# mLSTM chunk loop: order of the tensor engine's key and query steps, and of the vector engine's state updates, output low halves and gated numerators

A Trainium2 kernel in raw Bass, reviewed for correctness before it was run.

## The reference

~~~python
import jax, jax.numpy as jnp
from jax import lax
import numpy as np
D_MODEL = 1024
BATCH = 1
SEQ = 1024
DEPTH = 2
DEC_BATCH = 1
DEC_SEQ = 32
PAST_LEN = 128
CHUNK = 64
N_EVEN = (DEPTH + 1) // 2
N_ODD = DEPTH // 2
PLE_DIM = 256
NORM_EPS = 1e-6
NEG_INF = -1e30
CONV_W = 4
A_WIDTH = D_MODEL // 2
A_BLOCKS = 8
A_BLK = A_WIDTH // A_BLOCKS
RG_C = 8.0
B_HEADS = 8
B_KV_HEADS = 2
B_HEAD_DIM = 64
B_GROUPS = B_HEADS // B_KV_HEADS
B_Q = B_HEADS * B_HEAD_DIM
B_KV = B_KV_HEADS * B_HEAD_DIM
WINDOW = 128
WIN_CHUNKS = WINDOW // CHUNK
L0_IN = 2 * A_WIDTH + B_Q + 2 * B_KV
L0_MIX = A_WIDTH + B_Q
C_WIDTH = D_MODEL
C_HEADS = 4
C_HEAD_DIM = C_WIDTH // C_HEADS
C_QK_BLK = 4
L1_IN = 3 * C_WIDTH + 2 * C_HEADS
D_FF = ((8 * D_MODEL + 3 * 256 - 1) // (3 * 256)) * 256
kernel_name = 'hybrid_streaming_rglru_swa_mlstm_step'
def _rmsnorm(x, g):
    x32 = x.astype(jnp.float32)
    y = x32 * lax.rsqrt(jnp.mean(x32 * x32, axis=-1, keepdims=True) + NORM_EPS)
    return (y * g.astype(jnp.float32)).astype(x.dtype)
def _causal_conv(u, buf, w, b):
    t = u.shape[1]
    full = jnp.concatenate([buf.astype(u.dtype), u], axis=1)
    out = b + w[0] * full[:, 0:t]
    for j in range(1, CONV_W):
        out = out + w[j] * full[:, j:j + t]
    return out, full[:, t:]
def _block_diag(x, w):
    nb, bs, _ = w.shape
    xb = x.reshape(x.shape[:-1] + (nb, bs))
    return jnp.einsum('ntgi,gij->ntgj', xb, w).reshape(x.shape)
def _rglru(u, h0, w_r, b_r, w_i, b_i, lam):
    u32 = u.astype(jnp.float32)
    r = jax.nn.sigmoid(_block_diag(u32, w_r) + b_r)
    i = jax.nn.sigmoid(_block_diag(u32, w_i) + b_i)
    log_a = -RG_C * r * jax.nn.softplus(-lam.astype(jnp.float32))
    a = jnp.exp(log_a)
    bx = jnp.sqrt(-jnp.expm1(2.0 * log_a)) * (i * u32)
    bx = bx.at[:, 0].add(a[:, 0] * h0.astype(jnp.float32))
    def comb(left, right):
        a1, b1 = left
        a2, b2 = right
        return a1 * a2, a2 * b1 + b2
    _, h = lax.associative_scan(comb, (a, bx), axis=1)
    return h, h[:, -1]
def _alibi_slopes():
    s = 2.0 ** (-8.0 * jnp.arange(1, B_HEADS + 1, dtype=jnp.float32) / B_HEADS)
    return s.reshape(B_KV_HEADS, B_GROUPS)
def _band(a):
    nc = a.shape[1]
    parts = [jnp.pad(a, ((0, 0), (j, 0), (0, 0), (0, 0), (0, 0)))[:, :nc] for j in range(WIN_CHUNKS, -1, -1)]
    return jnp.concatenate(parts, axis=2)
def _band_bias(nc, slopes):
    c = jnp.arange(nc)[:, None]
    qpos = c * CHUNK + jnp.arange(CHUNK)[None, :]
    back = jnp.repeat(jnp.arange(WIN_CHUNKS, -1, -1), CHUNK)
    kchunk = c - back[None, :]
    kpos = kchunk * CHUNK + jnp.tile(jnp.arange(CHUNK), WIN_CHUNKS + 1)[None, :]
    dist = jnp.abs(qpos[:, :, None] - kpos[:, None, :]).astype(jnp.float32)
    bias = -slopes[None, :, :, None, None] * dist[:, None, None, :, :]
    return jnp.where((kchunk >= 0)[:, None, None, None, :], bias, NEG_INF)
def _attend(q, k, v, bias, sinks):
    s = jnp.einsum('...qkgd,...skd->...kgqs', q.astype(jnp.float32), k.astype(jnp.float32))
    s = s * (B_HEAD_DIM ** -0.5) + bias
    sink = jnp.broadcast_to(sinks.astype(jnp.float32)[:, :, None, None], s.shape[:-1] + (1,))
    p = jax.nn.softmax(jnp.concatenate([s, sink], axis=-1), axis=-1)[..., :-1]
    return jnp.einsum('...kgqs,...skd->...qkgd', p, v.astype(jnp.float32))
def _mix_ab(xn, conv0, h0, cache_k, cache_v, w_in, conv_w, conv_b, w_r, b_r, w_i, b_i, lam, sinks, w_out):
    n_b, t, _ = xn.shape
    proj = xn @ w_in
    g, u, q, k, v = jnp.split(proj, [A_WIDTH, 2 * A_WIDTH, 2 * A_WIDTH + B_Q, 2 * A_WIDTH + B_Q + B_KV], axis=-1)
    uc, new_conv = _causal_conv(u, conv0, conv_w, conv_b)
    hs, h_last = _rglru(uc, h0, w_r, b_r, w_i, b_i, lam)
    y_a = (hs * jax.nn.gelu(g.astype(jnp.float32))).astype(xn.dtype)
    qh = q.reshape(n_b, t, B_KV_HEADS, B_GROUPS, B_HEAD_DIM)
    kh = k.reshape(n_b, t, B_KV_HEADS, B_HEAD_DIM)
    vh = v.reshape(n_b, t, B_KV_HEADS, B_HEAD_DIM)
    slopes = _alibi_slopes()
    sk = sinks.reshape(B_KV_HEADS, B_GROUPS)
    if cache_k is None:
        nc = t // CHUNK
        qb = qh.reshape(n_b, nc, CHUNK, B_KV_HEADS, B_GROUPS, B_HEAD_DIM)
        kb = _band(kh.reshape(n_b, nc, CHUNK, B_KV_HEADS, B_HEAD_DIM))
        vb = _band(vh.reshape(n_b, nc, CHUNK, B_KV_HEADS, B_HEAD_DIM))
        o = _attend(qb, kb, vb, _band_bias(nc, slopes), sk).reshape(n_b, t, B_Q)
        rows = min(WINDOW, t)
        new_k, new_v = kh[:, t - rows:], vh[:, t - rows:]
    else:
        w_rows = cache_k.shape[1]
        kf = jnp.concatenate([cache_k.astype(kh.dtype), kh], axis=1)
        vf = jnp.concatenate([cache_v.astype(vh.dtype), vh], axis=1)
        qpos = PAST_LEN + jnp.arange(t)
        kpos = PAST_LEN - w_rows + jnp.arange(w_rows + t)
        dist = jnp.abs(qpos[:, None] - kpos[None, :]).astype(jnp.float32)
        bias = -slopes[:, :, None, None] * dist[None, None]
        o = _attend(qh, kf, vf, bias, sk).reshape(n_b, t, B_Q)
        new_k, new_v = kh, vh
    y = jnp.concatenate([y_a, o.astype(xn.dtype)], axis=-1) @ w_out
    return y, new_conv, h_last, new_k, new_v
def _mlstm_chunk(carry, xs):
    c_m, n_m, m = carry
    q, k, v, ig, lf = xs
    l = q.shape[1]
    f_cum = jnp.cumsum(lf, axis=1).transpose(0, 2, 1)
    igh = ig.transpose(0, 2, 1)
    causal = jnp.tril(jnp.ones((l, l), dtype=bool))
    dlog = jnp.where(causal, f_cum[..., :, None] - f_cum[..., None, :] + igh[..., None, :], -jnp.inf)
    inter = f_cum + m[..., None]
    m_t = jnp.maximum(inter, dlog.max(axis=-1))
    dw = jnp.exp(dlog - m_t[..., None])
    s = jnp.einsum('nthd,nshd->nhts', q, k) * dw
    w_prev = jnp.exp(inter - m_t)
    num = jnp.einsum('nhts,nshd->nthd', s, v) + w_prev.transpose(0, 2, 1)[..., None] * jnp.einsum('nthd,nhde->nthe', q, c_m)
    den = s.sum(axis=-1) + w_prev * jnp.einsum('nthd,nhd->nht', q, n_m)
    norm = jnp.maximum(jnp.abs(den), jnp.exp(-m_t))
    h = num / norm.transpose(0, 2, 1)[..., None]
    f_last = f_cum[..., -1]
    wlog = f_last[..., None] - f_cum + igh
    m_new = jnp.maximum(f_last + m, wlog.max(axis=-1))
    ws = jnp.exp(wlog - m_new[..., None])
    decay = jnp.exp(f_last + m - m_new)
    c_new = decay[..., None, None] * c_m + jnp.einsum('nhs,nshd,nshe->nhde', ws, k, v)
    n_new = decay[..., None] * n_m + jnp.einsum('nhs,nshd->nhd', ws, k)
    return (c_new, n_new, m_new), h
def _mix_c(xn, conv0, c0, n0, m0, w_in, b_gate, conv_w, conv_b, w_q, w_k, norm_g, w_out):
    n_b, t, _ = xn.shape
    proj = xn @ w_in
    u, v, o, gates = jnp.split(proj, [C_WIDTH, 2 * C_WIDTH, 3 * C_WIDTH], axis=-1)
    gates = gates.astype(jnp.float32) + b_gate.astype(jnp.float32)
    ig = gates[..., :C_HEADS]
    lf = jax.nn.log_sigmoid(gates[..., C_HEADS:])
    uc, new_conv = _causal_conv(u, conv0, conv_w, conv_b)
    uc = jax.nn.silu(uc.astype(jnp.float32))
    hshape = (n_b, t, C_HEADS, C_HEAD_DIM)
    q = _block_diag(uc, w_q).reshape(hshape)
    k = _block_diag(uc, w_k).reshape(hshape) * (C_HEAD_DIM ** -0.5)
    vv = v.astype(jnp.float32).reshape(hshape)
    l = min(t, CHUNK)
    nc = t // l
    def blocks(a):
        return jnp.moveaxis(a.reshape((n_b, nc, l) + a.shape[2:]), 1, 0)
    state0 = (c0.astype(jnp.float32), n0.astype(jnp.float32), m0.astype(jnp.float32))
    (c1, n1, m1), hs = lax.scan(_mlstm_chunk, state0, (blocks(q), blocks(k), blocks(vv), blocks(ig), blocks(lf)))
    h = jnp.moveaxis(hs, 0, 1).reshape(hshape)
    h = jax.nn.sigmoid(o.astype(jnp.float32)).reshape(hshape) * h
    mu = jnp.mean(h, axis=-1, keepdims=True)
    var = jnp.mean(jnp.square(h - mu), axis=-1, keepdims=True)
    h = ((h - mu) * lax.rsqrt(var + NORM_EPS)).reshape(n_b, t, C_WIDTH) * norm_g.astype(jnp.float32)
    y = h.astype(xn.dtype) @ w_out
    return y, new_conv, c1, n1, m1
def _swiglu(x, w_in, w_out):
    gate, up = jnp.split(x @ w_in, 2, axis=-1)
    return (jax.nn.silu(gate) * up) @ w_out
def _trunk(x, p, cache, w):
    n_b = x.shape[0]
    h = x
    a_conv, a_h, b_k, b_v, c_conv, c_c, c_n, c_m = [], [], [], [], [], [], [], []
    for li in range(DEPTH):
        j = li // 2
        hn = _rmsnorm(h, w['norm_mix_g'][li])
        if li % 2 == 0:
            if cache is None:
                conv0 = jnp.zeros((n_b, CONV_W - 1, A_WIDTH), x.dtype)
                h0 = jnp.zeros((n_b, A_WIDTH), jnp.float32)
                ck, cv = None, None
            else:
                conv0, h0 = cache['a_conv'][j], cache['a_h'][j]
                ck, cv = cache['b_k'][j], cache['b_v'][j]
            y, s_conv, s_h, s_k, s_v = _mix_ab(hn, conv0, h0, ck, cv, w['ab_w_in'][j], w['ab_conv_w'][j], w['ab_conv_b'][j], w['ab_w_r'][j], w['ab_b_r'][j], w['ab_w_i'][j], w['ab_b_i'][j], w['ab_lambda'][j], w['ab_sinks'][j], w['ab_w_out'][j])
            a_conv.append(s_conv)
            a_h.append(s_h)
            b_k.append(s_k)
            b_v.append(s_v)
        else:
            if cache is None:
                conv0 = jnp.zeros((n_b, CONV_W - 1, C_WIDTH), x.dtype)
                c0 = jnp.zeros((n_b, C_HEADS, C_HEAD_DIM, C_HEAD_DIM), jnp.float32)
                n0 = jnp.zeros((n_b, C_HEADS, C_HEAD_DIM), jnp.float32)
                m0 = jnp.zeros((n_b, C_HEADS), jnp.float32)
            else:
                conv0, c0, n0, m0 = cache['c_conv'][j], cache['c_C'][j], cache['c_n'][j], cache['c_m'][j]
            y, s_conv, s_c, s_n, s_m = _mix_c(hn, conv0, c0, n0, m0, w['c_w_in'][j], w['c_b_gate'][j], w['c_conv_w'][j], w['c_conv_b'][j], w['c_w_q'][j], w['c_w_k'][j], w['c_norm_g'][j], w['c_w_out'][j])
            c_conv.append(s_conv)
            c_c.append(s_c)
            c_n.append(s_n)
            c_m.append(s_m)
        h = h + y
        h = h + _swiglu(_rmsnorm(h, w['norm_ffn_g'][li]), w['ffn_w_in'][li], w['ffn_w_out'][li])
        h = h + jax.nn.sigmoid(h @ w['ple_w_gate'][li]) * (p[li] @ w['ple_w_proj'][li])
    y_out = _rmsnorm(h, w['final_g'])
    return (y_out, jnp.stack(a_conv), jnp.stack(a_h), jnp.stack(b_k), jnp.stack(b_v), jnp.stack(c_conv), jnp.stack(c_c), jnp.stack(c_n), jnp.stack(c_m))
def setup_inputs(seed: int = 0) -> dict:
    key = jax.random.key(seed)
    ks = iter(jax.random.split(key, 48))
    def nrm(shape, scale):
        return jax.random.normal(next(ks), shape, jnp.float32) * scale
    win_rows = min(WINDOW, PAST_LEN)
    u = jax.random.uniform(next(ks), (N_EVEN, A_WIDTH), jnp.float32, minval=0.9, maxval=0.999)
    s = u ** (1.0 / RG_C)
    lam = jnp.log(s) - jnp.log1p(-s)
    b_gate = jnp.concatenate([nrm((N_ODD, C_HEADS), 0.1), jnp.linspace(3.0, 6.0, C_HEADS)[None, :] + nrm((N_ODD, C_HEADS), 0.1)], axis=-1)
    return {
        'x_prompt': nrm((BATCH, SEQ, D_MODEL), 1.0),
        'x_sample': nrm((DEC_BATCH, DEC_SEQ, D_MODEL), 1.0),
        'cache_a_conv': nrm((N_EVEN, DEC_BATCH, CONV_W - 1, A_WIDTH), 1.0),
        'state_a_h': nrm((N_EVEN, DEC_BATCH, A_WIDTH), 0.5),
        'cache_b_k': nrm((N_EVEN, DEC_BATCH, win_rows, B_KV_HEADS, B_HEAD_DIM), 1.0),
        'cache_b_v': nrm((N_EVEN, DEC_BATCH, win_rows, B_KV_HEADS, B_HEAD_DIM), 1.0),
        'cache_c_conv': nrm((N_ODD, DEC_BATCH, CONV_W - 1, C_WIDTH), 1.0),
        'state_c_C': nrm((N_ODD, DEC_BATCH, C_HEADS, C_HEAD_DIM, C_HEAD_DIM), 0.1),
        'state_c_n': nrm((N_ODD, DEC_BATCH, C_HEADS, C_HEAD_DIM), 0.1),
        'state_c_m': nrm((N_ODD, DEC_BATCH, C_HEADS), 0.5),
        'p_prompt': nrm((DEPTH, BATCH, SEQ, PLE_DIM), 1.0),
        'p_sample': nrm((DEPTH, DEC_BATCH, DEC_SEQ, PLE_DIM), 1.0),
        'norm_mix_g': 1.0 + nrm((DEPTH, D_MODEL), 0.01),
        'norm_ffn_g': 1.0 + nrm((DEPTH, D_MODEL), 0.01),
        'final_g': 1.0 + nrm((D_MODEL,), 0.01),
        'ab_w_in': nrm((N_EVEN, D_MODEL, L0_IN), D_MODEL ** -0.5),
        'ab_conv_w': nrm((N_EVEN, CONV_W, A_WIDTH), CONV_W ** -0.5),
        'ab_conv_b': nrm((N_EVEN, A_WIDTH), 0.01),
        'ab_w_r': nrm((N_EVEN, A_BLOCKS, A_BLK, A_BLK), A_BLK ** -0.5),
        'ab_b_r': nrm((N_EVEN, A_WIDTH), 0.1),
        'ab_w_i': nrm((N_EVEN, A_BLOCKS, A_BLK, A_BLK), A_BLK ** -0.5),
        'ab_b_i': nrm((N_EVEN, A_WIDTH), 0.1),
        'ab_lambda': lam,
        'ab_sinks': nrm((N_EVEN, B_HEADS), 0.5),
        'ab_w_out': nrm((N_EVEN, L0_MIX, D_MODEL), L0_MIX ** -0.5),
        'c_w_in': nrm((N_ODD, D_MODEL, L1_IN), D_MODEL ** -0.5),
        'c_b_gate': b_gate,
        'c_conv_w': nrm((N_ODD, CONV_W, C_WIDTH), CONV_W ** -0.5),
        'c_conv_b': nrm((N_ODD, C_WIDTH), 0.01),
        'c_w_q': nrm((N_ODD, C_WIDTH // C_QK_BLK, C_QK_BLK, C_QK_BLK), C_QK_BLK ** -0.5),
        'c_w_k': nrm((N_ODD, C_WIDTH // C_QK_BLK, C_QK_BLK, C_QK_BLK), C_QK_BLK ** -0.5),
        'c_norm_g': 1.0 + nrm((N_ODD, C_WIDTH), 0.01),
        'c_w_out': nrm((N_ODD, C_WIDTH, D_MODEL), C_WIDTH ** -0.5),
        'ffn_w_in': nrm((DEPTH, D_MODEL, 2 * D_FF), D_MODEL ** -0.5),
        'ffn_w_out': nrm((DEPTH, D_FF, D_MODEL), D_FF ** -0.5),
        'ple_w_proj': nrm((DEPTH, PLE_DIM, D_MODEL), PLE_DIM ** -0.5),
        'ple_w_gate': nrm((DEPTH, D_MODEL, D_MODEL), D_MODEL ** -0.5),
    }
def reference(x_prompt, x_sample, cache_a_conv, state_a_h, cache_b_k, cache_b_v, cache_c_conv, state_c_C, state_c_n, state_c_m, p_prompt, p_sample, norm_mix_g, norm_ffn_g, final_g, ab_w_in, ab_conv_w, ab_conv_b, ab_w_r, ab_b_r, ab_w_i, ab_b_i, ab_lambda, ab_sinks, ab_w_out, c_w_in, c_b_gate, c_conv_w, c_conv_b, c_w_q, c_w_k, c_norm_g, c_w_out, ffn_w_in, ffn_w_out, ple_w_proj, ple_w_gate):
    w = dict(norm_mix_g=norm_mix_g, norm_ffn_g=norm_ffn_g, final_g=final_g, ab_w_in=ab_w_in, ab_conv_w=ab_conv_w, ab_conv_b=ab_conv_b, ab_w_r=ab_w_r, ab_b_r=ab_b_r, ab_w_i=ab_w_i, ab_b_i=ab_b_i, ab_lambda=ab_lambda, ab_sinks=ab_sinks, ab_w_out=ab_w_out, c_w_in=c_w_in, c_b_gate=c_b_gate, c_conv_w=c_conv_w, c_conv_b=c_conv_b, c_w_q=c_w_q, c_w_k=c_w_k, c_norm_g=c_norm_g, c_w_out=c_w_out, ffn_w_in=ffn_w_in, ffn_w_out=ffn_w_out, ple_w_proj=ple_w_proj, ple_w_gate=ple_w_gate)
    (y_prompt, pa_conv, pa_h, pb_k, pb_v, pc_conv, pc_C, pc_n, pc_m) = _trunk(x_prompt, p_prompt, None, w)
    cache = dict(a_conv=cache_a_conv, a_h=state_a_h, b_k=cache_b_k, b_v=cache_b_v, c_conv=cache_c_conv, c_C=state_c_C, c_n=state_c_n, c_m=state_c_m)
    (y_sample, sa_conv, sa_h, sb_k, sb_v, sc_conv, sc_C, sc_n, sc_m) = _trunk(x_sample, p_sample, cache, w)
    return (y_prompt, y_sample, pa_conv, pa_h, pb_k, pb_v, pc_conv, pc_C, pc_n, pc_m, sa_conv, sa_h, sb_k, sb_v, sc_conv, sc_C, sc_n, sc_m)
_drawn_inputs = setup_inputs
def setup_inputs(seed=0):
    import zlib
    import numpy as np
    out = dict(_drawn_inputs(seed))
    spreads = {}
    factors = {'norm_mix_g': 2.767,
     'norm_ffn_g': 4.786,
     'final_g': 32.905,
     'ab_sinks': 32.312,
     'c_conv_b': 2.822,
     'c_norm_g': 64.0,
     'state_c_n': 8.0,
     'state_c_m': 7.332}
    for name, (base, spread) in spreads.items():
        noise = np.random.default_rng([zlib.crc32(name.encode()), seed]).standard_normal(out[name].shape)
        drawn = base * np.exp(spread * noise) if base else spread * noise
        out[name] = __import__('jax').numpy.asarray(drawn.astype(out[name].dtype))
    for name, factor in factors.items():
        out[name] = (out[name] * factor).astype(out[name].dtype)
    return out
~~~

## The kernel before

This version passed the check below.

Parts that the change does not touch are left out, as marked.

~~~python
from contextlib import ExitStack
import numpy as np
import concourse.bass as bass
from concourse import mybir
F32 = mybir.dt.float32
F32R = mybir.dt.float32r
ALU = mybir.AluOpType
ACT = mybir.ActivationFunctionType
AX = mybir.AxisListType
ds = bass.ds
P = 128
D = 1024
KT = D // P
TP, TS = 1024, 32
TOK = TP + TS
NT = 3
TW = TOK // NT
LAST = TP - 2 * TW
EPS = 1e-6
NEG = -1e30
AT = 4
UA = 3 + TP + 3 + TS
CA = UA - 3
SA = TP + 3
HD = 64
SLOTS = 11
NQ = 9
CH = 9
H = 4
HC = 256
UC = 3 + TP + 3 + P
CC = UC - 3
F_TILES = 22
FCH = F_TILES // 2
SLOPE = [2.0 ** -(h + 1) for h in range(8)]
# ... lines 36 to 47 left out
NBLK = B1_PLE + B_PLE
NW = 4
NRAW = 2
VEC = {}
# ... lines 52 to 57 left out
NVEC = (_at + 7) // 8 * 8
# ... lines 59 to 70 left out
def build(nc, I, O):
    with ExitStack() as ctx:
# ... lines 73 to 75 left out
        def sem(name):
            return ctx.enter_context(nc.semaphore(name))
# ... lines 78 to 80 left out
        XP = KT * TOK + 96
# ... lines 82 to 163 left out
        ps = ctx.enter_context(nc.psum_tensor("ps", [P, 8, 512], F32))
        def bank(b, n=TW):
            return ps[:, b, 0:n]
        xsave = nc.dram_tensor("xsave", [P, KT, TOK], F32, kind="Internal").ap()
        vod = nc.dram_tensor("vod", [CH, P, 2 * D], F32, kind="Internal").ap()
# ... lines 169 to 172 left out
        ACT_HIGH = [b for b0 in (B0_FFN, B1_GATE, B1_FFN) for b in (b0, b0 + 1)]
# ... lines 174 to 279 left out
        ch_ready = sem("ch_ready")
        cl_ready = sem("cl_ready")
        c_zero = sem("c_zero")
        c0_in = sem("c0_in")
        across_done = sem("across_done")
        block = ctx.enter_context(nc.Block())
        TAKEN = [CH - 1] + list(range(CH - 1))
# ... lines 287 to 298 left out
        TAIL = {"out0": by_tile + last_half}
# ... lines 300 to 302 left out
        SKIP = {"out0": 8, "gate0": 0, "out1": 0, "gate1": 0}
        PHASE = {1: "out0", 2: "gate0", 3: "out1", 4: "gate1"}
# ... lines 305 to 310 left out
        FILL = {0: (3,), 2: (4,), 3: (5,), 4: (6,), 6: (7,), 9: (8,), 10: (9,), 11: (10,), 12: (11,),
# ... lines 312 to 323 left out
        def q_filled(n):
            last = (q_cols(n)[0] + q_cols(n)[1] - 1) // TW
            return 4 * last
        def tail_sums(ni):
            return (sqsum_o, sqb_o) if ni % 2 else (sqsum, sqb_g)
# ... lines 329 to 344 left out
        XLN = {n: KT * NT * j for j, n in enumerate(("mix0", "ffn0", "ple0", "mix1", "ffn1", "ple1"))}
        DA = 24
        def hilo(pe, out, whi, wlo, mhi, mlo, first, last):
            pe.matmul(out, whi, mhi, start=first, stop=False)
            pe.matmul(out, whi, mlo, start=False, stop=False)
            return pe.matmul(out, wlo, mhi, start=False, stop=last)
        @block.sync
        def _(sp):
# ... lines 353 to 366 left out
        def _(pool):
# ... lines 368 to 371 left out
            pool.memset(seeds[:, 4:5], 0.0).then_inc(silu_done, 2)
            for j, s_ in enumerate((rt_ready, rstd_ready, ss_done, xt_ready, xl_ready, cl_ready, num_read, cup_read,
                                    hb_ready, htr_done, ple_added)):
                pool.memset(seeds[:, 8 + j:9 + j], 0.0).then_inc(s_, 1)
# ... lines 376 to 403 left out
        def _(pe):
# ... lines 405 to 414 left out
            def tail_phase(phase, b0, ni, xl_at=None, last_chunk=None):
                for u, (j, tt) in enumerate(TAIL[phase]):
                    if u < SKIP[phase]:
                        continue
                    if last_chunk is not None and u == 2:
                        pe.wait_ge(cl_ready, 1 + 2 * (CH - 1))
                        transpose_h(last_chunk)
                    if last_chunk is not None and u == 4:
                        pe.wait_ge(cl_ready, 1 + 2 * CH)
                    pe.wait_ge(raw_free, split_count(b0 + j))
                    pe.wait_ge(acc_free, tail_free(phase, u) - 6)
                    slot = (b0 + j) % NW
                    for k in range(KT):
                        if xl_at is not None and j == 0:
                            pe.wait_ge(xl_ready, 1 + xl_at + KT * tt + k + 1)
                        mm = hilo(pe, bank(tail_bank(phase, u)), wh[:, slot, k, :], wl[:, slot, k, :],
# ... lines 431 to 433 left out
                    first = 18 if ni < 4 else 17
                    if ni != 2 and u in (first, first + 4):
                        norm_sum(ni, (u - first) // 4)
            def dense(slot, b, free, bank0, xl_at=None):
                pe.wait_ge(raw_free, split_count(b))
                for tt in range(NT):
                    pe.wait_ge(acc_free, free + tt + 1)
                    for k in range(KT):
                        if xl_at is not None:
                            pe.wait_ge(xl_ready, 1 + xl_at + KT * tt + k + 1)
                        mm = hilo(pe, bank((bank0 + tt) % 6), wh[:, slot, k, :], wl[:, slot, k, :],
# ... lines 445 to 516 left out
            def outputs(h):
# ... lines 518 to 521 left out
                if h >= 1:
                    pe.wait_ge(o_read, h)
                if kvh == 0 and n >= 1:
                    pe.wait_ge(oh_ready, n)
                    if n - 1 in LOW_O:
# ... lines 527 to 561 left out
            def ffn(layer, b0):
                xl_at = XLN[f"ffn{layer}"]
                c0 = FCH * layer
                def up(cx, b, slot0, first=False):
                    for f in range(2):
                        pe.wait_ge(raw_free, split_count(b + 2 * f + 1))
                        for tt in range(NT):
                            pair = 6 * cx + 3 * f + tt
                            if first and f == 0:
                                out = f"out{layer}"
                                last = max(u for u in range(18, 24) if tail_bank(out, u) in (2 * tt, 2 * tt + 1))
                                pe.wait_ge(acc_free, tail_free(out, last))
                                if tt == 1:
                                    norm_sum(1 + 2 * layer, NT - 1)
                            if not (first and f == 0):
                                pe.wait_ge(pair_read, pair - 2)
                            if not first and f == 0:
                                pe.wait_ge(down_added, DA + 24 * (cx - 2) + 18 + 2 * tt)
                            for w in range(2):
                                slot = (slot0 + 2 * f + w) % NW
                                for k in range(KT):
                                    if first and f == 0 and w == 0:
                                        pe.wait_ge(xl_ready, 1 + xl_at + KT * tt + k + 1)
                                    mm = hilo(pe, bank(2 * tt + w), wh[:, slot, k, :], wl[:, slot, k, :],
# ... lines 586 to 640 left out
                pe.wait_ge(raw_free, split_count(B0_IN + p))
                slot = (B0_IN + p) % NW
                for k in range(KT):
                    if p == 0:
                        pe.wait_ge(xl_ready, 1 + XLN["mix0"] + KT * tt + k + 1)
                    mm = hilo(pe, bank((OFF["in0"] + u) % 6), wh[:, slot, k, :], wl[:, slot, k, :],
                              xh[:, k, tt * TW:(tt + 1) * TW], xl[:, k, tt * TW:(tt + 1) * TW],
                              k == 0, k == KT - 1)
                mm.then_inc(acc_done if tt < NT - 1 else block_done, 1)
                if u in (3, 6, 9):
                    norm_sum(0, (3, 6, 9).index(u))
                if u == 12:
                    pe.wait_ge(m0_in, 16 * 5)
                if u in (12, 14, 17):
                    lru_gates((12, 14, 17).index(u))
                if u == 20:
                    transpose_v()
                if u == 23:
                    pe.wait_ge(v_ready, 3)
                    lru_gates(3)
            attention()
            pe.wait_ge(mix_low, LOW_O[NQ - 1])
            tail_phase("out0", B0_OUT, 1)
            ffn(0, B0_FFN)
            ple(0, B0_PLE)
            dense(B1_GATE % NW, B1_GATE, FREE0["g1"] - 6, OFF["g1"], XLN["mix1"])
            for tt in range(NT):
                norm_sum(2, tt)
            dense_loop("u1", B1_U, KT)
            def rows_to_columns():
                pe.wait_ge(rows_ready, 1)
                pe.wait_ge(c_in, 16 * 4)
                for cc in range(CH):
                    for q in range(4):
                        r = (0, 5, 4, 1)[q]
                        pe.transpose(ps[:, 6, (cc * 4 + q) * 4:(cc * 4 + q + 1) * 4],
                                     rows[:, r, cc * P:(cc + 1) * P], ident[0:4, 0:4])
                for h in range(H):
                    mm = pe.matmul(ps[:, 6, 256 + CH * h:256 + CH * (h + 1)], sel[:, h, :], rsmall[:, 32:32 + CH],
                                   start=True, stop=True)
                for cc in range(CH):
                    n = P if cc < CH - 1 else TS
                    mm = pe.transpose(ps[0:n, 6, 320 + 4 * cc:324 + 4 * cc], rstd[0:4, cc * P:cc * P + n], ident[0:4, 0:4])
                mm.then_inc(cols_done, 1)
            for half in range(2):
                for i in range(0, 2):
                    for pr in range(2):
                        slot = (2 * pr + B1_VO) % NW
                        pair = 4 * half + 2 * i + pr
                        b = B1_VO + 2 * pair
                        pe.wait_ge(raw_free, split_count(b + 1))
                        for j in range(CH):
                            if pair == 0 and j == 3:
                                rows_to_columns()
                            u = CH * pr + j
                            pe.wait_ge(acc_free, FREE0["vo1"] - 6 + 9 * pair + j + 1)
                            for k in range(KT):
                                mh = xh_flat[:, k * TOK + j * P:k * TOK + (j + 1) * P]
                                ml = xl_flat[:, k * TOK + j * P:k * TOK + (j + 1) * P]
                                out = ps[:, (u + OFF["vo1"]) % 6, 0:2 * P]
                                mm = hilo(pe, out, mh, ml, wh[:, slot:slot + 2, k, :], wl[:, slot:slot + 2, k, :],
                                          k == 0, k == KT - 1)
                            if j < CH - 1:
                                mm.then_inc(acc_done, 1)
                            else:
                                mm.then_inc(block_done, 2)
            def front(n):
                ucol = TP + 3 if n == 0 else TAKEN[n] * P
                pe.wait_ge(num_read, 1 + 4 * n)
                def project(w, b0):
                    for h in range(H):
                        cols_h = slice(h * P, (h + 1) * P)
                        for half in range(2):
                            rows_h = slice(64 * half, 64 * half + 64)
                            for f in range(2):
                                at_p = 64 * (half ^ f)
                                mm = pe.matmul(ps[at_p:at_p + 64, b0 + half, cols_h], cbd[rows_h, w, 2 * h + f, rows_h],
                                               uu[rows_h, 2 * h + f, ds(ucol, P)], start=True, stop=True)
                    mm.then_inc(qk_done, 1)
                project(1, 2)
                pe.wait_ge(cup_read, 1 + 8 * n)
                for h in range(H):
                    mm = pe.matmul(ps[:, 4, h * P:(h + 1) * P], sel[:, h, :], arow[:, ds(TAKEN[n] * P, P)],
                                   start=True, stop=True)
                mm.then_inc(ab_done, 1)
                if n >= 2:
                    pe.wait_ge(cl_ready, 1 + 2 * (n - 2) + 2)
                project(0, 6)
                pe.wait_ge(qk_out, 2 * n + 1)
                for t in range(KT):
                    mm = pe.transpose(ps[:, t // 4, (t % 4) * P:(t % 4 + 1) * P], ck[:, 4 * (t % 2) + t // 2, :],
                                      ident[:, :])
                mm.then_inc(ktr_done, 1)
                pe.wait_ge(qk_out, 2 * n + 2)
                for h in range(H):
                    for dk in range(2):
                        mm = pe.matmul(ps[:, 5, h * P:(h + 1) * P], ck[:, 4 * dk + h, :], cq[:, 4 * dk + h, :],
                                       start=(dk == 0), stop=(dk == 1))
                mm.then_inc(st_done, 1)
            def transpose_h(n):
                pe.wait_ge(hb_ready, 1 + 4 * n + 4)
                for t in range(KT):
                    mm = pe.transpose(ps[:, 6 + t // 4, (t % 4) * P:(t % 4 + 1) * P],
                                      hb[:, t // 2, (t % 2) * P:(t % 2 + 1) * P], ident[:, :])
                mm.then_inc(htr_done, 1)
            def chunk(n, last):
                def across(h):
                    if h >= 2:
                        pe.wait_ge(iq_ready, across_count(n, h - 2))
                    for dk in range(2):
                        mm = pe.matmul(bank((7, 3)[h % 2], HC + 1), cq[:, 4 * dk + h, :], cs[:, h, dk, :],
                                       start=(dk == 0), stop=(dk == 1))
                    mm.then_inc(across_done, 1)
                def within(h):
                    if h >= 2:
                        pe.wait_ge(num_read, 1 + 4 * n + h - 1)
                    pe.matmul(bank((6, 2)[h % 2], HC + 1), sw[:, h, :], vb[:, h, :], start=True, stop=True).then_inc(num_done, 1)
                if n == 0:
                    pe.wait_ge(c0_in, 16 * 4)
                else:
                    pe.wait_ge(cup_read, 1 + 8 * n)
                if n != 1:
                    across(0)
                    across(1)
                pe.wait_ge(v_in, 16 * (n + 1))
                pe.wait_ge(sw_ready, n + 1)
                within(0)
                within(1)
                for h in (2, 3):
                    if n != 1:
                        across(h)
                    within(h)
                pe.wait_ge(kw_ready, 4 * n + 4)
                for u in range(8):
                    if u == 4 and last is not None:
                        pe.wait_ge(num_read, 1 + 4 * n + 3)
                        transpose_h(last)
                    if u >= 4:
                        pe.wait_ge(cup_read, 1 + 8 * n + u - 3)
                    pe.matmul(bank((0, 1, 4, 5)[u % 4], HC + 1), kw[:, u, :], vb[:, u // 2, :],
                              start=True, stop=True).then_inc(cup_done, 1)
            pe.wait_ge(acc_free, FREE0["vo1"] + 72)
            pe.wait_ge(silu_done, KT + 2)
            pe.wait_ge(cols_out, 2)
            pe.wait_ge(c_zero, 1)
            front(0)
            chunk(0, None)
            for i in range(1, CH):
                front(i)
                chunk(i, i - 1)
            pe.wait_ge(cl_ready, 1 + 2 * (CH - 2))
            pe.wait_ge(num_read, 1 + 4 * CH)
            pe.wait_ge(cup_read, 1 + 8 * CH)
            tail_phase("out1", B1_OUT, 3, last_chunk=CH - 1)
            ffn(1, B1_FFN)
            ple(1, B1_PLE)
            norm_sum(4, NT - 1)
        @block.vector
        def _(dve):
            step = Steps(dve, dve_step)
            def rstd_of(ni, tt):
                g = 3 * ni + tt
                dve.wait_ge(rt_ready, 1 + g + 1)
                dve.reciprocal(rstd[:, tt * TW:(tt + 1) * TW], rt[:, :]).then_inc(rstd_ready, 1)
            def low(ni, tt, k):
                sl = slice(tt * TW, (tt + 1) * TW)
                gname, stage = (("g_mix0", "mix0"), ("g_ffn0", "ffn0"), ("g_mix1", "mix1"), ("g_ffn1", "ffn1"))[ni]
                dve.wait_ge(xh_ready, XLN[stage] + KT * tt + k + 1)
                dve.scalar_tensor_tensor(xl[:, k, sl], x[:, k, sl], vec(gname, k), xh[:, k, sl].bitcast(F32),
                                         ALU.mult, ALU.subtract).then_inc(xl_ready, 1)
            def clear_sums(ni):
                dve.memset(tail_sums(ni)[0][:, :], 0.0).then_inc(sq_added, 1)
            def add_squares(ni, u):
                sums, sqb = tail_sums(ni)
                tt = TAIL[PHASE[ni]][u][1]
                sl = slice(tt * TW, (tt + 1) * TW)
                dve.wait_ge(sq_ready, squares_at(ni, u))
                dve.wait_ge(sq_added, sums_at(ni, u) - 1)
                dve.tensor_tensor(sums[:, sl], sqb[:, u % 2, :], sums[:, sl], ALU.add).then_inc(sq_added, 1)
# ... lines 820 to 824 left out
            def tail_phase(ni, add):
# ... lines 826 to 828 left out
                for u in range(skip, 24):
                    if ni == 4 and u == 23:
                        rstd_of(4, 1)
                        for k in range(3):
                            final(1, k)
                    add(u)
                    if u >= 1:
                        add_squares(ni, u - 1)
                    if ni < 4 and u >= 17:
                        for k in (0, 1):
                            low(ni, (u - 17) // 4, 2 * ((u - 17) % 4) + k)
                        if u == 20 and ni != 2:
                            rstd_of(ni, 0)
                    if ni == 4 and u == 19:
                        rstd_of(4, 0)
                    if ni == 4 and 20 <= u < 23:
                        for k in range(3 * (u - 20), min(3 * (u - 19), KT)):
                            final(0, k)
# ... lines 847 to 884 left out
            def ffn(layer):
# ... lines 886 to 897 left out
                def hidden(cx, b, par):
                    def scale(v):
# ... lines 900 to 903 left out
                        else:
                            dve.wait_ge(block_done, done_count(b + 2 * f + 1))
                        if cx == c0 and f == 0:
                            dve.wait_ge(rstd_ready, 1 + 3 * (1 + 2 * layer) + tt + 1)
                        dve.tensor_tensor(tmpa[:, v % 3, :], bank(2 * tt), rstd[:, sl], ALU.mult).then_inc(gate_scaled, 1)
# ... lines 909 to 918 left out
                def add(cx, b, rest=None):
                    for u in range(24):
                        mo, tt = u // 3, u % 3
                        if rest is not None and u == 2:
                            product(rest, 5)
                        if rest is not None and u in (6, 10):
                            hidden_low(rest, (rest - c0) % 2, 4 + (u - 6) // 4)
                        if u % 12 == 11:
# ... lines 927 to 1116 left out
            def after(h):
# ... lines 1118 to 1123 left out
                dve.wait_ge(o_done, h + 1)
                if kvh == 0 and n >= 1:
                    dve.wait_ge(ot_done, n)
                ov = ps[0:w, 6, :].rearrange("p (g a d) -> p g a d", g=4, a=2)[:, :, kvh, :]
                dve.tensor_tensor(otok[0:w, :, kvh, :], ov,
                                  r[5].rearrange("p (g o) -> p g o", o=1).to_broadcast([w, 4, HD]),
                                  ALU.mult).then_inc(o_read, 1)
            def out_low(n):
                col, w = q_cols(n)
                dve.wait_ge(oh_ready, n + 1)
# ... lines 1134 to 1163 left out
            for h in range(2 * NQ):
                if h % 2 == 0 and h // 2 - 1 in LOW_O:
                    out_low(h // 2 - 1)
                if h + 1 < 2 * NQ:
                    before(h + 1)
# ... lines 1169 to 1182 left out
            fill_add(15)
            out_low(NQ - 1)
            dve.wait_ge(x_in, 16 * 2)
            out_phase("out0", B0_OUT, 1, 0)
# ... lines 1187 to 1194 left out
            R = [rows[:, j, :] for j in range(6)]
# ... lines 1196 to 1247 left out
                    cv = ct[j][:, :]
                    def uv(o):
                        return uu[:, ds(n, 1), o:o + CC].rearrange("p a t -> p (a t)")
                    def cvec(name, o):
                        return vecs[:, ds(VEC[name] + o + n, 1)]
                    step.mark(dve.tensor_tensor(uu[:, n, 3:3 + TP], uu[:, n, 3:3 + TP], rstd[:, 0:TP], ALU.mult))
                    step(dve.tensor_tensor(uu[:, n, 6 + TP:6 + TOK], uu[:, n, 6 + TP:6 + TOK], rstd[:, TP:TOK],
                                           ALU.mult))
                    step(dve.tensor_scalar(cv, uv(0), cvec("c_w", 0), cvec("c_b", 0), ALU.mult, ALU.add))
                    for o in range(1, 4):
                        ins = dve.scalar_tensor_tensor(cv, uv(o), cvec("c_w", 8 * o), cv, ALU.mult, ALU.add)
                        if o < 3:
                            step(ins)
                        else:
                            ins.then_inc(ct_ready, 1)
            dve.wait_ge(silu_done, KT + 2)
            dve.memset(vb[:, :, HC:HC + 1], 1.0).then_inc(c_zero, 1)
            dve.wait_ge(c_zero, 1)
            dve.wait_ge(c0_in, 16 * 4)
            def decays(n):
                dve.wait_ge(ab_done, n + 1)
                dve.tensor_tensor(dw[:, :, :], ps[:, 4, :].rearrange("p (h t) -> p h t", h=H),
                                  cmask[:, :].rearrange("p (o t) -> p o t", o=1).to_broadcast([P, H, P]),
                                  ALU.add).then_inc(dwm_ready, 1)
            def weigh(n):
                dve.wait_ge(dw_ready, n + 1)
                dve.wait_ge(st_done, n + 1)
                dve.tensor_tensor(sw[:, :, :].rearrange("p h t -> p (h t)"), ps[:, 5, :],
                                  dw[:, :, :].rearrange("p h t -> p (h t)"), ALU.mult).then_inc(sw_ready, 1)
            def out_low(n):
                col, width = chunk_cols(n)
                for t in range(KT):
                    if t % 4 == 0:
                        dve.wait_ge(ch_ready, 2 * n + t // 4 + 1)
                    ins = dve.scalar_tensor_tensor(xl[:, t, ds(col, width)],
                                                   ps[:, 6 + t // 4, (t % 4) * P:(t % 4) * P + width], vec("c_g", t),
                                                   xh[:, t, ds(col, width)].bitcast(F32), ALU.mult, ALU.subtract)
                    if t % 4 < 3:
                        step.mark(ins)
                    else:
                        ins.then_inc(cl_ready, 1)
            def update(n, u):
                dve.wait_ge(cup_done, 8 * n + u + 1)
                csv = cs[:, u // 2, u % 2, :]
                src = bank((0, 1, 4, 5)[u % 4], HC + 1)
                if n == 1:
                    dve.wait_ge(c_sent, 16 * 4)
                    dve.tensor_copy(csv, src).then_inc(cup_read, 1)
                else:
                    dve.scalar_tensor_tensor(csv, csv, decay_col(TAKEN[n], u // 2), src,
                                             ALU.mult, ALU.add).then_inc(cup_read, 1)
            def normalise(h):
                dve.tensor_scalar(hb[:, h, :], hb[:, h, :], st[:, 24 + 2 * h:25 + 2 * h], st[:, 44 + h:45 + h],
                                  ALU.subtract, ALU.mult).then_inc(hb_ready, 1)
            def normalised(n):
                dve.wait_ge(sd_ready, n + 1)
                step(dve.reciprocal(st[:, 44:48], st[:, 40:44]))
            def chunk(n, last, nxt):
                def numerator(h):
                    dve.wait_ge(num_done, 4 * n + h + 1)
                    if n == 1:
                        dve.tensor_copy(iq[:, h, :], bank((6, 2)[h % 2], HC + 1)).then_inc(num_read, 1)
                    else:
                        dve.wait_ge(iq_ready, across_count(n, h))
                        dve.tensor_tensor(iq[:, h, :], bank((6, 2)[h % 2], HC + 1), iq[:, h, :],
                                          ALU.add).then_inc(num_read, 1)
                numerator(0)
                numerator(1)
                if last is not None:
                    normalised(last)
                    normalise(0)
                numerator(2)
                if last is not None:
                    normalise(1)
                    normalise(2)
                numerator(3)
                if last is not None:
                    normalise(3)
                dve.wait_ge(num_read, 1 + 4 * n + 4)
                step(dve.scalar_tensor_tensor(st[:, 32:36], iq[:, :, HC], -1.0, iq[:, :, HC], ALU.mult, ALU.max))
                step(dve.tensor_tensor(st[:, 32:36], st[:, 32:36],
                                       cols[:, ds(TAKEN[n], 1), 2, :].rearrange("p a h -> p (a h)"), ALU.max))
                step(dve.reciprocal(st[:, 36:40], st[:, 32:36]))
                for u in range(4):
                    update(n, u)
                dve.wait_ge(o_in, 16 * (n + 1))
                dve.wait_ge(htr_done, 1 + n)
                for h in range(H):
                    step.mark(dve.scalar_tensor_tensor(hb[:, h, :], iq[:, h, 0:HC], st[:, 36 + h:37 + h],
                                                       ob[:, h, :], ALU.mult, ALU.mult))
                if nxt is None:
                    for u in range(4, 8):
                        update(n, u)
                else:
                    update(n, 4)
                    update(n, 5)
                    if last is not None:
                        out_low(last)
                    update(n, 6)
                    update(n, 7)
                step.wait()
                for h in range(H):
                    step.mark(dve.bn_stats(st[:, 6 * h:6 * h + 6], hb[:, h, :]))
                step.wait()
                if nxt is not None:
                    decays(nxt)
                for h in range(H):
                    dve.bn_aggr(st[:, 24 + 2 * h:26 + 2 * h], st[:, 6 * h:6 * h + 6]).then_inc(var_ready, 1)
                if nxt is not None:
                    weigh(nxt)
                elif last is not None:
                    out_low(last)
            def decay_col(n, h):
                return decay[:, ds(n, 1), h:h + 1].rearrange("p a h -> p (a h)")
            decays(0)
            weigh(0)
            chunk(0, None, 1)
            for i in range(1, CH - 1):
                chunk(i, i - 1, i + 1)
            chunk(CH - 1, CH - 2, None)
            normalised(CH - 1)
            for h in range(H):
                normalise(h)
            out_low(CH - 1)
            dve.wait_ge(x_in, 16 * 3)
            out_phase("out1", B1_OUT, 3, 1)
            ffn(1)
            ple(1, B1_PLE)
        @block.scalar
        def _(act):
            def squares(tt):
                act.wait_ge(xt_in[tt], 16)
                act.wait_ge(ss_done, 1 + tt)
                sl = slice(tt * TW, (tt + 1) * TW)
                for k in range(KT):
                    act.activation(sqx[:, (KT * tt + k) % 12, :], x[:, k, sl], ACT.Square).then_inc(sq_ready, 1)
            def root(ni, tt):
                g = 3 * ni + tt
                act.wait_ge(ss_done, 1 + g + 1)
                act.wait_ge(rstd_ready, 1 + g)
                act.activation(rt[:, :], bank(6 + tt % 2), ACT.Sqrt, bias=vec("eps"), scale=1.0 / D).then_inc(rt_ready, 1)
            def high(ni, tt, k):
                gname = ("g_mix0", "g_ffn0", "g_mix1", "g_ffn1")[ni]
                sl = slice(tt * TW, (tt + 1) * TW)
                act.activation(xh[:, k, sl], x[:, k, sl], ACT.Copy, scale=vec(gname, k)).then_inc(xh_ready, 1)
            def input_squares(tt):
                sl = slice(tt * TW, (tt + 1) * TW)
                for k in range(KT):
                    n = KT * tt + k
                    if n >= 12:
                        act.wait_ge(in_added, (KT - 1) * ((n - 12) // KT) + max((n - 12) % KT, 1))
                    act.activation(sqx[:, n % 12, :], x[:, k, sl], ACT.Square).then_inc(sq_ready, 1)
            def input_norm():
                act.wait_ge(xt_in[0], 16)
                for k in range(KT):
                    high(0, 0, k)
                input_squares(0)
                act.wait_ge(xt_in[1], 16)
                for k in range(KT):
                    high(0, 1, k)
                root(0, 0)
                input_squares(1)
                act.wait_ge(xt_in[2], 16)
                for k in range(KT):
                    high(0, 2, k)
                root(0, 1)
                input_squares(2)
                root(0, 2)
                act.dma_start(dist[:, :, :], I["dist"]).then_inc(dist_in, 16)
            def square(ni, u, sem, count):
                j, tt = TAIL[PHASE[ni]][u]
                sqb = tail_sums(ni)[1]
                act.wait_ge(sem, count)
                if u >= 2:
                    act.wait_ge(sq_added, sums_at(ni, u - 2))
                act.activation(sqb[:, u % 2, :], x[:, j, tt * TW:(tt + 1) * TW], ACT.Square).then_inc(sq_ready, 1)
            def weight_high(b):
                act.wait_ge(raw_landed[b % NRAW], 16 * (b // NRAW + 1))
                act.wait_ge(block_done, b + 1)
                act.activation(wh[:, b % NW, :, :].rearrange("p k c -> p (k c)"), raw[:, b % NRAW, :],
                               ACT.Copy).then_inc(high_made, 1)
            def tail_norm(ni, u):
                if ni < 4 and u in (20, 21):
                    weight_high((B0_FFN, B1_GATE, B1_FFN)[ni - 1] + u - 20)
                if ni < 4:
                    if u >= 16:
                        for k in (0, 1):
                            high(ni, (u - 16) // 4, 2 * ((u - 16) % 4) + k)
                    if ni != 2 and u in (19, 23):
                        root(ni, (u - 19) // 4)
                    if u == 23:
# ... lines 1439 to 1617 left out
            for h in range(2 * NQ):
                if h % 2 == 0 and h >= 2:
                    out_high(h // 2 - 1)
                copy_p(h)
# ... lines 1622 to 1708 left out
            for half, func in ((0, ACT.Copy), (1, ACT.Sigmoid)):
                for i in range(0, 2):
                    for pr in range(2):
                        for j in range(CH):
                            vo_out(4 * half + 2 * i + pr, pr, 2 * half + i, func, j)
                            if half == 0 and j in (3, 7):
                                silu(4 * i + 2 * pr + j // 4, j // 4)
            def load_v(n):
# ... lines 1717 to 1744 left out
            def deviation(n):
                act.wait_ge(var_ready, 4 * n + 4)
                act.activation(st[:, 40:44], st[:, 25:32:2], ACT.Sqrt, bias=vec("eps")).then_inc(sd_ready, 1)
            def chunk(n, last, nxt):
                act.wait_ge(cup_read, 1 + 8 * n)
                for h in range(H):
                    if n != 1:
                        act.wait_ge(across_done, across_count(n, h))
                        act.activation(iq[:, h, :], bank((7, 3)[h % 2], HC + 1), ACT.Copy,
                                       scale=cols[:, ds(TAKEN[n], 1), 1, h:h + 1].rearrange("p a h -> p (a h)")).then_inc(iq_ready, 1)
                    if h == 1 and last is not None:
                        deviation(last)
                if last is not None:
                    out_high(last)
                if nxt is not None:
                    act.wait_ge(cup_done, 8 * n + 8)
                    load_v(nxt)
                    keys_queries(nxt)
                    act.wait_ge(cup_read, 1 + 8 * n + 8)
                    load_o(nxt)
                    if n == 0:
                        for half in range(2):
                            for f in range(2):
                                act.dma_start(half_tile(O["c_o"][1], half, f), state_half(cs, half, f)).then_inc(c_sent, 16)
                    act.activation(seeds[:, 7:8], seeds[:, 0:1], ACT.Exp)
                    powers(nxt)
            for j in range(2):
                act.wait_ge(stage_out[j], 16 + 16 * CH * 4)
# ... lines 1773 to 1787 left out
            for half in range(2):
                for f in range(2):
                    act.dma_start(half_tile(O["c_o"][0], half, f), state_half(cs, half, f)).then_inc(c_sent, 16)
            act.wait_ge(cl_ready, 1 + 2 * CH)
            act.wait_ge(c_sent, 16 * 8)
            act.dma_start(praw[:, :, :], I["pT"][1]).then_inc(p_in, 16)
# ... lines 1794 to 1814 left out
_OUT = {"yT": (P, KT, TOK), "a_conv_o": (P, AT, 6), "a_h_o": (P, 2, AT), "k_o": (P, P + TS), "v_o": (P, P + TS),
        "c_conv_o": (P, KT, 6), "c_o": (2, P, H, 2, HC + 1), "m_o": (H, 2)}
def kernel(x_prompt, x_sample, cache_a_conv, state_a_h, cache_b_k, cache_b_v, cache_c_conv, state_c_C, state_c_n,
# ... lines 1818 to 1900 left out
    ins = {n: nc.dram_tensor(n, v.shape, F32, kind="ExternalInput").ap() for n, v in a.items()}
    outs = {n: nc.dram_tensor(n, s, F32, kind="ExternalOutput").ap() for n, s in _OUT.items()}
# ... lines 1903 to 1919 left out
~~~

## The change

The change shortens the per-chunk critical path of the mLSTM loop. On the tensor engine, the key transposes now come right after the key copy, and the query projection, which needs banks 6 and 7 back from `out_low`, comes later. On the vector engine, all eight state updates run back to back and `out_low(last)` follows them. `cup_read` and `cl_ready` therefore advance earlier, and the next chunk's front can start before the gated product and its statistics are done.

~~~diff
--- before.py
+++ after.py
@@ -722,16 +722,16 @@
                 for h in range(H):
                     mm = pe.matmul(ps[:, 4, h * P:(h + 1) * P], sel[:, h, :], arow[:, ds(TAKEN[n] * P, P)],
                                    start=True, stop=True)
                 mm.then_inc(ab_done, 1)
-                if n >= 2:
-                    pe.wait_ge(cl_ready, 1 + 2 * (n - 2) + 2)
-                project(0, 6)
                 pe.wait_ge(qk_out, 2 * n + 1)
                 for t in range(KT):
                     mm = pe.transpose(ps[:, t // 4, (t % 4) * P:(t % 4 + 1) * P], ck[:, 4 * (t % 2) + t // 2, :],
                                       ident[:, :])
                 mm.then_inc(ktr_done, 1)
+                if n >= 2:
+                    pe.wait_ge(cl_ready, 1 + 2 * (n - 2) + 2)
+                project(0, 6)
                 pe.wait_ge(qk_out, 2 * n + 2)
                 for h in range(H):
                     for dk in range(2):
                         mm = pe.matmul(ps[:, 5, h * P:(h + 1) * P], ck[:, 4 * dk + h, :], cq[:, 4 * dk + h, :],
@@ -1329,23 +1329,17 @@
                                        cols[:, ds(TAKEN[n], 1), 2, :].rearrange("p a h -> p (a h)"), ALU.max))
                 step(dve.reciprocal(st[:, 36:40], st[:, 32:36]))
                 for u in range(4):
                     update(n, u)
+                for u in range(4, 8):
+                    update(n, u)
+                if nxt is not None and last is not None:
+                    out_low(last)
                 dve.wait_ge(o_in, 16 * (n + 1))
                 dve.wait_ge(htr_done, 1 + n)
                 for h in range(H):
                     step.mark(dve.scalar_tensor_tensor(hb[:, h, :], iq[:, h, 0:HC], st[:, 36 + h:37 + h],
                                                        ob[:, h, :], ALU.mult, ALU.mult))
-                if nxt is None:
-                    for u in range(4, 8):
-                        update(n, u)
-                else:
-                    update(n, 4)
-                    update(n, 5)
-                    if last is not None:
-                        out_low(last)
-                    update(n, 6)
-                    update(n, 7)
                 step.wait()
                 for h in range(H):
                     step.mark(dve.bn_stats(st[:, 6 * h:6 * h + 6], hb[:, h, :]))
                 step.wait()
~~~

## The check

The check is the build for the chip, then a run in the instruction-level simulator with its race detector on. The run must end, and the outputs must be finite and agree with the reference within bounds. The ways it can end:

A. it passes
B. a data race: two accesses to the same memory (SBUF, PSUM or DRAM) that nothing orders, a PSUM bank conflict among them
C. a semaphore race: a wait that different increments can meet, or an increment or clear that is not ordered with a wait and can change what the wait sees
D. deadlock or hang: instructions wait on each other for ever, whether the build finds the cycle, the simulator stops, or the run times out
E. NaN or inf turns up in an output or on the way
F. wrong values: finite, but they differ from the reference by more than the check allows
G. a read of memory that was never written or still holds another tile's data, or an access out of bounds
H. the build refuses the kernel: no space, an operand or instruction that the hardware rules do not allow, or a check of the builder such as low-precision accumulation
I. the chip stops the program with an error

## The review, before the run

**PE order in `front(n)`.** Banks 6 and 7 are now written later, behind the same `cl_ready` wait plus `qk_out >= 2*n+1`. Every earlier guard still precedes the write. Banks 0 and 1 are written after `cup_read >= 1+8*n`, as before. The score product still waits for `qk_out >= 2*n+2`. The hidden `keys_queries` would deadlock only if it waited for both projections before its first copy. The separate counts `2*n+1` and `2*n+2` speak against that.

**DVE progress.** Updates 4 to 7 need `cup_done` up to 8n+8. PE reaches those matmuls after `transpose_h(last)`, which needs `num_read >= 1+4n+3` and the four `normalise` calls. All of these come earlier in DVE order. `out_low(last)` needs `ch_ready` from ACT's `out_high(last)`, which ACT reaches before its `cup_done` wait. No cycle is visible. The last trip (`nxt is None`) still calls `out_low(last)` exactly once, in the final `elif`.

**PSUM.** Updates read banks 0, 1, 4 and 5, and PE rewrites them only after `cup_read`. `out_low` reads banks 6 and 7 after `ch_ready`, and PE reuses them after `cl_ready`. Both are safe.

**`hb`.** The write still follows `dve.wait_ge(htr_done, 1 + n)`. Safe.

**What `cup_read` also protected.** Before the change, update 7 came after the four products that read `iq[:, h, 0:HC]` and `ob[:, h, :]`. A `cup_read` of 1+8n+8 therefore also meant that those reads were over. The kernel relies on in-order completion like this elsewhere: in `out_low` only every fourth instruction raises `cl_ready`. After the change, update 7 precedes the products, so `cup_read` says nothing about them.

- **`iq`:** ACT overwrites it in chunk n+1 after `cup_read >= 1+8(n+1)`, which no longer covers the reads. ACT first runs `powers(nxt)`, which should wait for `dwm_ready` from `decays(nxt)`. That instruction comes after `step.wait()` on the products, so `iq` stays ordered.
- **`ob`:** it has one slot and no chunk index. ACT does `act.wait_ge(cup_read, 1 + 8 * n + 8)` and then `load_o(nxt)`, before `powers(nxt)`. At n = 0 the wait is for 9, which update 7 supplies. DVE then still has to wait on `o_in` and issue four products reading `ob`. Nothing visible holds back the DMA that overwrites `ob` for chunk 1.

**Other possible edges for `ob`.** `keys_queries(nxt)` runs before the load, but its inputs come from PE's `front(n+1)`. That waits for `num_read`, `cup_read` and, for n+1 >= 2, `cl_ready` of `out_low(n-1)`. `out_low` used to follow the products and now precedes them, so this second accidental edge is gone too. `var_ready` is awaited by ACT only in the next chunk's `deviation(last)`, after the load. DVE's own `o_in >= 16*(n+1)` orders the load of chunk n before its products, not the load of n+1 after them.

**Shared semaphore.** `load_o(n+1)` can now be issued before DVE has passed its wait for `load_o(n)`. Increments of the later DMA could help to meet that wait. The Trainium skill's DMA page warns against two transfers in flight on one semaphore. This is a second symptom, and the data write comes before its increment.

**Timing and numerics.** ACT copies keys and queries between update 7 and the load, so the products may well finish first and the values come out right. A detector that goes by ordering flags the pair anyway. Formulas, shapes and dtypes are unchanged.

Least trusted: the reload of `ob` by `load_o(nxt)` behind `cup_read`. What could save it is a wait inside a hidden body such as that of `load_o`, but at the loads the visible style puts such guards outside the helpers.

A 9%, B 73%, C 9%, D 5%, E 1%, F 1%, G 1%, H 0.5%, I 0.5%.

Forecast: B.

## The result

The version failed with a data race.

~~~text
RaceCondition: Single-core race (core 0)
WRITE(ob_114) without proper synchronization with prior op READ(ob_114) which is DVE instruction #1241, but this WRITE is only synchronized with DVE instructions through #1240. The current op is SDMA packets on HWDGE queue of Activation (qActDynamicHW) engines 0,1,2,3,4,5,6,7,8,9,10,11,12,13,14,15 (#100 on engine 0).
Prior Instruction I-23131 : DVE TensorScalarPtr wait:S[htr_done]>=1 out=[dt.float32@hb_119_set:[[1024, 128], [1, 256]]] in=[dt.float32@iq_123_set:[[1028, 128], [1, 256]], dt.float32@st_124_set+36:[[128, 128], [1, 1]], dt.float32@ob_114_set:[[1024, 128], [1, 256]]] op0=AluOpType.mult reverse0=False op1=AluOpType.mult reverse1=False apply_transpose=False is_tensor_scalar_addr=False is_scalar_tensor_tensor=True is_tensor_tensor_scan=False negate_second_output=False  update:S[dve_step]++1
Current Instruction I-27117 : ACT DMACopy wait:S[cup_read]>=9 out=[dt.float32@ob_114_set:[[1024, 128], [1, 1024]]] in=[dt.float32@vod_set+1024:[[2048, 128], [1, 1024]]] queue=qActDynamicHW mode=Copy oob_is_err=True cce_op=AluOpType.bypass single_packet=False ant_dge_precooked=True  update:S[o_in]+=16
~~~

## The repair

A later version passed the same check. Against the failing version:

~~~diff
--- before.py
+++ after.py
@@ -276,18 +276,19 @@
         var_ready = sem("var_ready")
         sd_ready = sem("sd_ready")
         hb_ready = sem("hb_ready")
         htr_done = sem("htr_done")
         ch_ready = sem("ch_ready")
         cl_ready = sem("cl_ready")
         c_zero = sem("c_zero")
         c0_in = sem("c0_in")
         across_done = sem("across_done")
+        ob_read = sem("ob_read")
         block = ctx.enter_context(nc.Block())
         TAKEN = [CH - 1] + list(range(CH - 1))
         def chunk_cols(i):
             return (TP, TS) if i == 0 else (TAKEN[i] * P, P)
         def half_tile(a, half, f):
             return a[64 * half:64 * half + 64, :, f, :]
         def state_half(a, half, f):
             at_p = 64 * (half ^ f)
             return a[at_p:at_p + 64, :, half, :]
@@ -1331,20 +1332,25 @@
                 for u in range(4):
                     update(n, u)
                 for u in range(4, 8):
                     update(n, u)
                 if nxt is not None and last is not None:
                     out_low(last)
                 dve.wait_ge(o_in, 16 * (n + 1))
                 dve.wait_ge(htr_done, 1 + n)
                 for h in range(H):
-                    step.mark(dve.scalar_tensor_tensor(hb[:, h, :], iq[:, h, 0:HC], st[:, 36 + h:37 + h],
-                                                       ob[:, h, :], ALU.mult, ALU.mult))
+                    ins = dve.scalar_tensor_tensor(hb[:, h, :], iq[:, h, 0:HC], st[:, 36 + h:37 + h],
+                                                   ob[:, h, :], ALU.mult, ALU.mult)
+                    if h < H - 1:
+                        step.mark(ins)
+                    else:
+                        ins.then_inc(ob_read, 1)
+                dve.wait_ge(ob_read, n + 1)
                 step.wait()
                 for h in range(H):
                     step.mark(dve.bn_stats(st[:, 6 * h:6 * h + 6], hb[:, h, :]))
                 step.wait()
                 if nxt is not None:
                     decays(nxt)
                 for h in range(H):
                     dve.bn_aggr(st[:, 24 + 2 * h:26 + 2 * h], st[:, 6 * h:6 * h + 6]).then_inc(var_ready, 1)
                 if nxt is not None:
@@ -1742,27 +1748,28 @@
             def chunk(n, last, nxt):
                 act.wait_ge(cup_read, 1 + 8 * n)
                 for h in range(H):
                     if n != 1:
                         act.wait_ge(across_done, across_count(n, h))
                         act.activation(iq[:, h, :], bank((7, 3)[h % 2], HC + 1), ACT.Copy,
                                        scale=cols[:, ds(TAKEN[n], 1), 1, h:h + 1].rearrange("p a h -> p (a h)")).then_inc(iq_ready, 1)
                     if h == 1 and last is not None:
                         deviation(last)
+                        act.wait_ge(ob_read, n)
+                        load_o(n)
                 if last is not None:
                     out_high(last)
                 if nxt is not None:
                     act.wait_ge(cup_done, 8 * n + 8)
                     load_v(nxt)
                     keys_queries(nxt)
-                    act.wait_ge(cup_read, 1 + 8 * n + 8)
-                    load_o(nxt)
                     if n == 0:
+                        act.wait_ge(cup_read, 1 + 8 * n + 8)
                         for half in range(2):
                             for f in range(2):
                                 act.dma_start(half_tile(O["c_o"][1], half, f), state_half(cs, half, f)).then_inc(c_sent, 16)
                     act.activation(seeds[:, 7:8], seeds[:, 0:1], ACT.Exp)
                     powers(nxt)
             for j in range(2):
                 act.wait_ge(stage_out[j], 16 + 16 * CH * 4)
             act.wait_ge(c_zero, 1)
             load_v(0)
~~~

## Which parts matter

Each of these was run through the same check:

- only the part of the repair at lines 285 to 285 (from `block = ctx.enter_context(nc.Block())`) of the failing version: failed with a data race, as before
- only the part of the repair at lines 1757 to 1760 (from `act.wait_ge(cup_read, 1 + 8 * n + 8)`) of the failing version: deadlocked ("DeadlockException: Deadlock detected! / simulate(): machine quiescent with 50 timeline(s) still parked — deadlock: /   core 0 I-1214: parked on SemWait { wait: SyncWait { sync_type: semaphore, id: 106, ant_name: Some("block_done"), wait_mode: sem_ge_imm, wait_value: Some(129), wait_reg: None }, receive_overhead_ns: 35 }")
- the repair without its part at lines 1340 to 1341 (from `step.mark(dve.scalar_tensor_tensor(hb[:, h, :], iq[:, h, 0:HC], st[:, `) of the failing version: deadlocked ("DeadlockException: Deadlock detected! / simulate(): machine quiescent with 50 timeline(s) still parked — deadlock: /   core 0 I-1214: parked on SemWait { wait: SyncWait { sync_type: semaphore, id: 106, ant_name: Some("block_done"), wait_mode: sem_ge_imm, wait_value: Some(129), wait_reg: None }, receive_overhead_ns: 35 }")
- the repair without its part at lines 1751 to 1751 (from `if last is not None:`) of the failing version: deadlocked ("DeadlockException: Deadlock detected! / simulate(): machine quiescent with 50 timeline(s) still parked — deadlock: /   core 0 I-1214: parked on SemWait { wait: SyncWait { sync_type: semaphore, id: 106, ant_name: Some("block_done"), wait_mode: sem_ge_imm, wait_value: Some(129), wait_reg: None }, receive_overhead_ns: 35 }")
- the repair without its part at lines 1757 to 1760 (from `act.wait_ge(cup_read, 1 + 8 * n + 8)`) of the failing version: failed with a data race, as before

## Why

**The fault.** The change moves `update(n, 4)` to `update(n, 7)` ahead of the four gated products that read `ob[:, h, :]`. ACT's guard in front of the reload of `ob` stays as it was: `act.wait_ge(cup_read, 1 + 8 * n + 8)`, then `load_o(nxt)`. `ob` is indexed by head only, so every chunk uses the same bytes.

Before the change, the products stood between update 3 and update 4. The last `cup_read` increment of a chunk therefore came after them in DVE order, and the wait covered them without naming them. Now update 7 comes first, and `cup_read` says nothing about the products.

**The numbers.** The DMA in the message waits for `S[cup_read]>=9`. That is 1 + 8·0 + 8, so the load was issued by ACT's `chunk(0, None, 1)` and is `load_o(1)`. Its source `vod_set+1024` fits row `TAKEN[1]` = 0, second half. `cup_read` starts at 1 and eight updates bring it to 9.

The read is a product with `wait:S[htr_done]>=1` (1 + n with n = 0), `st_124_set+36` and `ob` at offset 0. It is head 0 of chunk 0. In chunk 0 `last` is None, so `out_low` is skipped and only waits stand between update 7 and that product. This agrees with "synchronized with DVE instructions through #1240" against a read at #1241.

**The repair.** Three parts work together.
- The fourth product raises `ob_read`.
- ACT loads later: in chunk n, after `deviation(last)`, it runs `act.wait_ge(ob_read, n)` and `load_o(n)`. At that count the products of chunks 0 to n-1 are over.
- The old `load_o(nxt)` is removed. The `cup_read` wait remains for n == 0 only, where it still guards the DMA that sends out `cs`.

This is a real order and does not merely silence the check: the DMA is issued only after a count that the last reader raises. Products 0 to 2 are covered because they precede the fourth on the same in-order engine. `dve.wait_ge(ob_read, n + 1)` replaces the `step.mark` that the fourth product lost, so that `bn_stats` of head 3 still waits for it. The repair without this line alone was not run.

**What the part runs decide.**
- The semaphore declaration alone leaves the race.
- The repair with the old load kept also races as before, so the added waits do not help while that load stands.
- Only removing the old load deadlocks. In DVE's chunk 1, `dve.wait_ge(o_in, 16 * (n + 1))` asks for 32. No load follows the one for chunk 0 (its call is in omitted lines), so DVE waits for an increment that nobody issues.
- The repair without the inserted ACT lines deadlocks for the same reason.
- Without the DVE part, ACT's first `act.wait_ge(ob_read, n)` stands in its chunk 1 and asks for 1. The only increment stood in the omitted part, so ACT waits for ever. DVE's later `out_low(0)` then lacks `ch_ready`.

These deadlock accounts are read from the code. The message prints one parked instruction, waiting for `block_done` 129, which is probably a later victim.

**Kept by the repair.** The PE reorder in `front(n)`, the eight updates back to back and the earlier `out_low(last)` all stay in the passing version.

**Not settled.** Moving the load to the next chunk may not be needed. Replacing the old guard with `act.wait_ge(ob_read, n + 1)` at the old place, with `cup_read` kept for n == 0, looks sufficient (not run). Whether two loads in flight on `o_in` would also have been flagged is not shown, since the run stopped at the first race.

## On a chip

It could do harm: the DMA may overwrite `ob` with chunk 1's gate while DVE still reads chunk 0's, giving finite wrong values. The Trainium skill's page "Trainium Architecture — The Big Picture" calls unsynchronised access to the same memory a real hazard. Whether the products win the race in practice, since ACT first runs `keys_queries(nxt)`, is a matter of timing that nothing shown settles.

## The review in hindsight

The forecast was right, and it named the exact pair: the products' read of `ob` and the reload by `load_o(nxt)` behind `cup_read`, at n = 0 with a wait for 9.

The deciding step was the section "What `cup_read` also protected". It did not stop at the buffers that `cup_read` guards by name. It asked which other reads used to come before update 7 in DVE order, found `iq` and `ob`, and then looked for another edge for each. For `ob` it checked `keys_queries`, `front(n+1)`, `var_ready` and `o_in`, and found that none held the load back.

It also kept timing apart from order: the products "may well finish first", yet the detector still flags the pair. That kept it from choosing wrong values or a pass.

The claim that `iq` stays ordered rested on a wait it could not see (`powers(nxt)` "should wait for `dwm_ready`"), and it said so. The repaired version puts no new wait before ACT's writes of `iq` for heads 0 and 1 and passes, which agrees with that claim. (Its `ob_read` wait does stand before the writes for heads 2 and 3.) There is no real flaw in the reasoning.

## What to carry to other kernels

When instructions move across one that raises a semaphore, list every wait on that semaphore and every access that used to come before the increment in engine order. A wait may protect a buffer that its name does not mention. For each single-slot buffer refilled by DMA, find the increment raised by the last reader, or by a later compute instruction of the same engine, on each engine that reads it, and check that the refill waits for it, directly or through other waits. A guard placed before a new refill does nothing for an old refill left behind its old wait: in the run that added the guard but kept the early refill, the race remained.
